# A change to a kernel

A Trainium2 kernel in raw Bass. Each change is traced through the code before it is run; then its result is given, and at the end why.

## The inputs

From the reference program:

~~~python
D_MODEL = 1024
BATCH = 1
SEQ = 512
DEPTH = 1
CHUNK = 64
D_MIX = D_MODEL
HEAD_DIM = 64
ATT_WIDTH = 3 * D_MIX // 8
ATT_HEADS = ATT_WIDTH // HEAD_DIM
ATT_PAST_CHUNKS = 8
ATT_BAND = (ATT_PAST_CHUNKS + 1) * CHUNK
REL_CLIP = 128
ML_WIDTH = 3 * D_MIX // 8
ML_HEADS = ML_WIDTH // HEAD_DIM
CONV_WIDTH = 4
GLA_WIDTH = D_MIX - ATT_WIDTH - ML_WIDTH
GLA_HEADS = 4
GLA_DV = GLA_WIDTH // GLA_HEADS
GLA_DK = GLA_DV // 2
GLA_KW = GLA_HEADS * GLA_DK
GLA_RANK = 16
GLA_TAU = 16.0
IN_SPLITS = (ATT_WIDTH, ATT_WIDTH, ATT_WIDTH, ATT_WIDTH,
             ML_WIDTH, ML_WIDTH, ML_WIDTH, ML_WIDTH, ML_HEADS, ML_HEADS, ML_WIDTH,
             GLA_KW, GLA_KW, GLA_WIDTH, GLA_RANK, GLA_WIDTH)
D_IN = sum(IN_SPLITS)
EPS = 1e-6
NEG = -1e30
DEPTH_2 = 2
MEM_LEN = 256
N_MIXERS = 3
N_MIX_HEADS = 12
MIX_WIDTH = N_MIX_HEADS * HEAD_DIM
N_MEM_HEADS = 4
MEM_WIDTH = N_MEM_HEADS * HEAD_DIM
OUT_WIDTH = MIX_WIDTH + MEM_WIDTH
Q_BLOCK = 128
MLA_Q_RANK = 256
MLA_KV_RANK = 128
def setup_inputs(seed=0):
    out = dict(first_inputs(seed))
    for name, value in second_inputs(seed + 1).items():
        if name != "x":
            out[name + "_2"] = value
    return out
def setup_inputs(seed=0):
    import zlib
    import numpy as np
    out = dict(_drawn_inputs(seed))
    spreads = {}
    factors = {'b_alpha': 3.353,
     'rel_bias': 8.0,
     'mem_norm_2': 8.0,
     'mem_q_gain_2': 8.0,
     'mem_k_gain_2': 8.0,
     'fox_q_gain_2': 3.997,
     'fox_k_gain_2': 4.813,
     'mla_qa_norm_2': 8.0,
     'mla_kva_norm_2': 5.508,
     'mla_q_gain_2': 8.0,
     'mla_k_gain_2': 8.0,
     'ffn_conv_b_2': 5.606}
    for name, (base, spread) in spreads.items():
        noise = np.random.default_rng([zlib.crc32(name.encode()), seed]).standard_normal(out[name].shape)
        drawn = base * np.exp(spread * noise) if base else spread * noise
        out[name] = jnp.asarray(drawn.astype(out[name].dtype))
    for name, factor in factors.items():
        out[name] = (out[name] * factor).astype(out[name].dtype)
    return out
~~~

## The kernel

This version passes the check below. Parts that the changes do not touch are left out, as marked.

~~~python
import itertools
from contextlib import ExitStack, contextmanager
import numpy as np
import concourse.bass as bass
from concourse import mybir
F32 = mybir.dt.float32
F32R = mybir.dt.float32r
BF16 = mybir.dt.bfloat16
I32 = mybir.dt.int32
ALU = mybir.AluOpType
ACT = mybir.ActivationFunctionType
AX = mybir.AxisListType.X
MUL, ADD, SUB, MAX, MIN = ALU.mult, ALU.add, ALU.subtract, ALU.max, ALU.min
P = 128
T = 512
# ... lines 16 to 78 left out
class Signal:
    def __init__(self, K, sem):
        self.K, self.sem, self.n = K, sem, 0
    def up(self, *names, frees=(), by=1):
        self.n += by
        for name in names:
            assert self.K.counting or self.K.value[name] == (self, self.n), name
            self.K.value[name] = (self, self.n)
        for name in frees:
            self.K.freed.setdefault(name, {})[id(self)] = (self, self.n)
        return self.sem, by
    def last(self):
        return self, self.n
class Waits:
    def __init__(self, e, K):
        self.e, self.K, self.seen = e, K, {}
    def wait_ge(self, signal, value):
        if value > self.seen.get(id(signal), 0):
            self.seen[id(signal)] = value
            self.e.wait_ge(signal.sem, value)
class Ring:
    def __init__(self, K, buffers, place=None):
        self.K, self.buffers, self.place, self.n = K, buffers, {} if place is None else place, 0
        K.rings.append(self)
# ... lines 103 to 106 left out
    def go_on_at(self, i):
        self.n = i
    def take(self, q, name):
        b = self.buffers[self.n % len(self.buffers)]
        self.n += 1
        self.place[name] = b
        return b.take(q, name)
    def __getitem__(self, name):
        return self.place.get(name, self.buffers[0]).t
class Buffer:
    def __init__(self, K, t, after=()):
        self.K, self.t, self.after, self.holder = K, t, after, None
    def take(self, q, name):
        if self.holder is not None:
            for signal, value in self.K.freed.get(self.holder, {}).values():
                q.wait_ge(signal, value)
            assert self.K.counting or self.holder in self.K.freed, (self.holder, name)
        else:
            for event in self.after:
                q.wait_ge(*self.K.at(event))
        self.holder = name
        return self.t
class Counted:
    def then_inc(self, sem, by):
        return self
class Counting:
    ins = Counted()
    def wait_ge(self, sem, value):
        pass
# ... lines 136 to 140 left out
class Kernel:
    def at(self, name):
        if self.counting:
            return self.value.get(name, (self.pe, 0))
        return self.value[name]
    def bank(self, name):
        return self.in_bank.get(name, self.RA.buffers[0]).t
# ... lines 148 to 150 left out
    def chunk(self, q, *key):
        i = self.nchunk
        self.nchunk += 1
        if self.counting:
            self.order.append(key)
            self.first_step.append(self.step)
        assert self.order[i] == key
        q.wait_ge(*self.at(("wlo", i)))
        kt, n = CHUNKS[key][3], CHUNKS[key][5]
        hi, lo = (w[i % 3][:, 0:kt * n].rearrange("p (k n) -> p k n", k=kt) for w in (self.whi, self.wlo))
        return i, hi, lo
    def used(self, i):
        if self.counting:
            self.last_step[i] = self.step
        return "wused", i
# ... lines 166 to 208 left out
def mm3(e, o, lh, ll, rh, rl, start, stop):
    e.matmul(o, lh, rh, start=start, stop=False)
    e.matmul(o, lh, rl, start=False, stop=False)
    return e.matmul(o, ll, rh, start=False, stop=stop)
class Parts:
    def __init__(self, gen, hi, lo, base=0):
        self.gen, self.hi, self.lo, self.base = gen, hi, lo, base
def pe_fm(e, q, K, key, x, kt, n, ring=None, rows=P, name=None):
    i, hi, lo = K.chunk(q, *key)
    o = (ring or K.RA).take(q, name or key)[0:rows, 0:n]
    for k in range(kt):
        q.wait_ge(*K.at((x.gen, "hi", k)))
        q.wait_ge(*K.at((x.gen, "lo", k)))
        z = mm3(e, o, hi[:, k, :], lo[:, k, :], x.hi[:, k, 0:n], x.lo[:, k, 0:n], k == 0, k == kt - 1)
    z.then_inc(*K.pe.up(name or key, K.used(i)))
def pe_pair(e, q, K, keys, x, kt, n, ring=None):
# ... lines 225 to 227 left out
        for key, (i, hi, lo), o in zip(keys, two, outs):
# ... lines 229 to 235 left out
def pe_tm(e, q, K, key, g, x, tiles, cols, mid=None):
    outs = []
    i, hi, lo = K.chunk(q, key, g, 0)
    for c in range(tiles):
        outs.append(K.RA.take(q, (key, g, "c", c))[:, 0:cols])
        for k in range(4):
            q.wait_ge(*K.at((x.gen, "hi", k)))
            q.wait_ge(*K.at((x.gen, "lo", k)))
            z = mm3(e, outs[c], x.hi[:, k, c * P:(c + 1) * P], x.lo[:, k, c * P:(c + 1) * P],
                    hi[:, k, :], lo[:, k, :], k == 0, False)
    z.then_inc(*K.pe.up(K.used(i)))
    if mid:
        mid()
    yield
    i, hi, lo = K.chunk(q, key, g, 1)
    for c in range(tiles):
        for k in range(4):
            q.wait_ge(*K.at((x.gen, "hi", k + 4)))
            q.wait_ge(*K.at((x.gen, "lo", k + 4)))
            z = mm3(e, outs[c], x.hi[:, k + 4, c * P:(c + 1) * P], x.lo[:, k + 4, c * P:(c + 1) * P],
                    hi[:, k, :], lo[:, k, :], False, k == 3)
        z.then_inc(*K.pe.up((key, g, "c", c), *([K.used(i)] if c == tiles - 1 else [])))
        yield
def pe_tiles(e, q, K, key, g, x, tiles, cols, extra=None):
    two = [K.chunk(q, key, g, half) for half in range(2)]
    for c in range(tiles):
        b = K.RP.take(q, (key, g, "c", c))
        for k in range(8):
            i, hi, lo = two[k // 4]
            q.wait_ge(*K.at((x.gen, "hi", k)))
            q.wait_ge(*K.at((x.gen, "lo", k)))
            z = mm3(e, b[:, 0:cols], x.hi[:, k, c * P:(c + 1) * P], x.lo[:, k, c * P:(c + 1) * P],
                    hi[:, k % 4, :], lo[:, k % 4, :], k == 0, k == 7)
        z.then_inc(*K.pe.up((key, g, "c", c), *([K.used(i) for i, hi, lo in two] if c == tiles - 1 else [])))
        if extra:
            extra(c)
        yield
def pe_turn(e, q, K, name, src, tiles, ring=None):
# ... lines 274 to 277 left out
def act_hi(e, q, K, name, bank, hi, scale=None):
# ... lines 279 to 284 left out
def dve_lo(e, q, K, name, bank, made, lo, hi, scale=None):
# ... lines 286 to 292 left out
def act_rstd(e, q, K, name, o, i, n, frees=()):
# ... lines 294 to 305 left out
    q.wait_ge(*K.at((name, "sq", tiles - 1, 1)))
# ... lines 307 to 316 left out
    def mset(name, ap, v, after=None):
# ... lines 318 to 344 left out
    e.tensor_copy(K.onesr[:], K.ones[:]).then_inc(*K.dve.up("onesr"))
# ... lines 346 to 584 left out
def dve_den(e, q, K):
# ... lines 586 to 589 left out
    def conv(m):
        b = K.bank(("mqk", m))
        t = K.tmp["cv", m]
        for s in range(1, 4):
            q.wait_ge(*K.at(("cv", m, s - 1)))
            e.scalar_tensor_tensor(out=t[:, s:T], in0=b[:, 0:T - s], scalar=K.col("conv_w", 4 * m + 3 - s), in1=t[:, s:T],
                                   op0=MUL, op1=ADD).then_inc(*K.dve.up(("cv", m, s), frees=[("mqk", m)] * (s == 3)))
# ... lines 597 to 621 left out
    for c in range(4):
# ... lines 623 to 628 left out
        if c == 1:
            dve_log_sigmoid(e, q, K, "fr", K.fr, 6)
            e.tensor_tensor_scan(K.Fsum, ones6, K.fr, 0.0, MUL, ADD).then_inc(*K.dve.up("Fsum"))
# ... lines 632 to 634 left out
        if c == 2:
# ... lines 636 to 638 left out
            e.tensor_tensor(K.em, K.Fsum, K.Am, ADD).then_inc(*K.dve.up("FA"))
# ... lines 640 to 646 left out
    e.tensor_tensor_scan(K.bT[:], K.ones[:, 0:1].to_broadcast([P, T]), al, 0.0, MUL, ADD).then_inc(
# ... lines 648 to 667 left out
    for c in range(4):
# ... lines 669 to 671 left out
        e.tensor_tensor(t, t, K.G[:, c, :], ADD).then_inc(*K.dve.up(("mg", "both", c)))
# ... lines 673 to 699 left out
def pool_den(e, q, K):
# ... lines 701 to 704 left out
    q.wait_ge(*K.pool.last())
    e.memset(K.U[0:64, :, 0:64], NEG).then_inc(*K.pool.up("U"))
    q.wait_ge(*K.pool.last())
    e.memset(K.mva[:, :, :, 64:65], 1.0).then_inc(*K.pool.up("mva1"))
    yield from steps(26)
    for c in range(4):
        q.wait_ge(*K.at("gains1"))
        q.wait_ge(*K.at(("G0", c)))
        q.wait_ge(*K.pool.last())
# ... lines 714 to 716 left out
    for c in range(4):
# ... lines 718 to 720 left out
        q.wait_ge(*K.pool.last())
        e.tensor_tensor(y, y, K.tmp["agt", c][:, 0:384], MUL).then_inc(*K.pool.up(("ya", c), frees=[("agt", c)]))
        yield
    for c in range(4):
        q.wait_ge(*K.at(("gg", "silu", c)))
        q.wait_ge(*K.pool.last())
        e.tensor_tensor(K.gg[:, c, :], K.gg[:, c, :], K.ggn[:], MUL).then_inc(*K.pool.up(("gg", c)))
        yield
def pool_masks(e, q, K):
    q.wait_ge(*K.at(("att", "fin", 2)))
    q.wait_ge(*K.pool.last())
    for i, b in enumerate(K.kl.buffers + K.ql.buffers):
        q.wait_ge(*K.pool.last())
        e.memset(b.t[:], 0.0).then_inc(*K.pool.up("levels0" if i == 3 else ("levels0", i)))
    q.wait_ge(*K.pool.last())
    e.memset(K.msk[:], 0.0).then_inc(*K.pool.up("msk0"))
    for li in range(3, 7):
# ... lines 738 to 740 left out
        q.wait_ge(*K.pool.last())
# ... lines 742 to 749 left out
def sp_again(e, q, K):
    x = K.d["x"].rearrange("a (c p) n -> p (a c) n", p=P)
    mem = K.d["mem_2"].rearrange("a (c p) n -> p (a c) n", p=P)
# ... lines 753 to 759 left out
    q.wait_ge(*K.at(("gl", "O", 3)))
    for c in range(2):
        e.dma_start(K.memt[:, c, :], mem[:, c, :]).then_inc(*K.mem_in[c].up(("mem_in", c), by=16))
    yield
class Head:
    def __init__(self, q, k, v, width, ready, v_ready, causal=False, bias=None, prep=None, low=None, add=None,
                 paired=False):
# ... lines 767 to 773 stand in the diff
        self.items = []
# ... lines 775 to 798 stand in the diff
        at = [(t, A.items[t][1], A.heads[A.items[t][0]], A.n(t), A.S.take(q, (A.name, "S", t))) for t in ts]
        z = {}
        for t, i, H, n, b in at:
            for r in H.ready:
                q.wait_ge(*K.at(r))
# ... lines 804 to 816 left out
        for t, i, H, n, b in at:
            z[t].then_inc(*K.pe.up((A.name, "S", t), frees=H.prep(None) if H.prep and i == 3 else ()))
# ... lines 819 to 821 left out
        q.wait_ge(*K.at((A.name, "P", t)))
        for j in range(n // P):
            z = e.transpose(b[:, j * P:(j + 1) * P], A.P[A.name, "P", t][:, j * P:(j + 1) * P], K.ident[:])
        z.then_inc(*K.pe.up((A.name, "T", t), frees=[(A.name, "P", t)]))
# ... lines 826 to 835 stand in the diff
                q.wait_ge(*K.at(r))
            z = e.matmul(o, A.pt[A.name, "pt", t][:, j * P:(j + 1) * P], A.heads[h].v(j), start=j == 0, stop=j == n // P - 1)
        z.then_inc(*K.pe.up((A.name, "pv", t), frees=[(A.name, "pt", t)]))
    for t in A.steps:
        if A.prep(t):
            for which in ("q", "k"):
                name, src, nz = A.prep(t)(which)
# ... lines 843 to 848 left out
        if 0 <= t < N and A.scored(t):
            score(A.scored(t))
        if 3 <= t <= N + 2:
# ... lines 852 to 862 left out
def act_att(e, q, K, A):
    N = len(A.items)
    def soft(t):
# ... lines 866 to 868 left out
        q.wait_ge(*K.at((A.name, "mx", t)))
        src = A.st[A.name, "s", t] if A.heads[h].bias else K.bank((A.name, "S", t))
        e.activation(p[:, 0:n], src[:, 0:n], ACT.Exp, bias=A.mx[:, h, i:i + 1], accum_out=A.rs[:, h, i:i + 1]).then_inc(
# ... lines 872 to 892 left out
def dve_att(e, q, K, A):
    N = len(A.items)
    def soft(t):
        h, i = A.items[t]
        n, m = A.n(t), A.mx[:, h, i:i + 1]
        if A.heads[h].bias:
            s = A.st.take(q, (A.name, "s", t))
            q.wait_ge(*K.at("U"))
            q.wait_ge(*K.at((A.name, "S", t)))
            e.tensor_tensor_reduce(s[:, 0:n], K.bank((A.name, "S", t))[:, 0:n], A.heads[h].bias(n), 1.0, -3e38, ADD, MAX,
                                   m).then_inc(*K.dve.up((A.name, "mx0", t), frees=[(A.name, "S", t)]))
            q.wait_ge(*K.at((A.name, "mx0", t)))
            e.tensor_scalar(m, m, -1.0, None, MUL).then_inc(*K.dve.up((A.name, "mx", t)))
        else:
            q.wait_ge(*K.at((A.name, "S", t)))
            e.tensor_reduce(m, K.bank((A.name, "S", t))[:, 0:n], AX, MAX, negate=True).then_inc(*K.dve.up((A.name, "mx", t)))
# ... lines 909 to 915 stand in the diff
        q.wait_ge(*K.at((A.name, "rr", p)))
        for i in range(4):
            ov = b[:, :].rearrange("p (h i n) -> p h i n", h=2, i=4)[:, :, i, :]
            e.tensor_tensor(A.out(p, i), ov, rr[:, :, i:i + 1].to_broadcast([P, 2, 64]), MUL).then_inc(
                *K.dve.up((A.name, "fin", p) if i == 3 else (A.name, "fin", p, i), frees=[(A.name, "O", p)] * (i == 3)))
    for t in A.steps:
        if A.prep(t):
            for which in ("q", "k"):
                name, scale, r = A.prep(t)(which + "h")
                hi, lo = K.mring[which][name]
                q.wait_ge(*K.at((name, "hi")))
                e.scalar_tensor_tensor(out=lo[:], in0=K.bank((name, "T"))[0:96, :], scalar=scale, in1=hi[:].bitcast(F32),
                                       op0=MUL, op1=SUB).then_inc(*K.dve.up((name, "lo"), frees=[(name, "T")]))
        if 1 <= t <= N:
            soft(t - 1)
        if A.st is None and 3 <= t <= N + 2:
# ... lines 932 to 939 stand in the diff
            dve_lo(e, q, K, (A.gen, "lo", kt), (A.name, "yT", p), (A.gen, "hi", kt), K.hlo[:, kt, :], K.hhi[:, kt, :])
        yield
def att_heads(K):
    def head(h):
# ... lines 944 to 971 left out
def pe_ml(e, q, K):
    for u in range(ML_STEPS):
# ... lines 974 to 979 left out
        at = [(h, J, K.RS1.take(q, ("ml", "S", h, J))) for h, J in ml_pair(u)]
# ... lines 981 to 986 left out
        if 4 <= u < 16:
# ... lines 988 to 998 left out
            if u % 2 == 1:
                z.then_inc(*K.pe.up(("ml", "O", h), frees=[("ml", "s", h)]))
        yield
def act_ml(e, q, K):
    for u in range(ML_STEPS):
# ... lines 1004 to 1012 left out
        for h in range(6):
            if u == ml_out(h):
                q.wait_ge(*K.at(("ml", "O", h)))
# ... lines 1016 to 1026 left out
def dve_ml(e, q, K):
    for u in range(ML_STEPS):
# ... lines 1029 to 1038 left out
        for h in range(6):
# ... lines 1040 to 1050 left out
            if u == ml_out(h) + 1:
                q.wait_ge(*K.at(("ml", "q", h)))
                e.tensor_reduce(K.small[:, 32 + 4 * h:36 + 4 * h],
                                K.tmp["ml", "q", h][:, 0:256].rearrange("p (i n) -> p i n", i=4),
                                AX, ADD).then_inc(*K.dve.up(("ml", "qsum", h), frees=[("ml", "q", h)]))
# ... lines 1056 to 1065 left out
def pool_ml(e, q, K):
    for u in range(ML_STEPS):
        for h, J in ml_pair(u):
            d = K.dts["ml", "d", h, J][:, 0:P]
            q.wait_ge(*K.at(("ml", "dexp", h, J)))
            q.wait_ge(*K.pool.last())
# ... lines 1072 to 1207 left out
def dve_gla(e, q, K):
# ... lines 1209 to 1230 left out
    def last(i):
# ... lines 1232 to 1302 left out
def act_wo1(e, q, K):
    def square(which, gi, c):
# ... lines 1305 to 1308 left out
        e.activation(t[:, 0:n], K.xt[:, c, g0:g0 + n], ACT.Square,
                     accum_out=K.sqs[:, c, "vw".index(which), gi:gi + 1]).then_inc(
# ... lines 1311 to 1314 left out
    for n, (gi, c) in enumerate(ITEMS):
# ... lines 1316 to 1318 left out
        if gi == 0 and c == 2:
            act_token_squares(e, q, K, "mem", K.memt, 2, 160, "mem_in")
            q.wait_ge(*K.at(("mem", "sum")))
# ... lines 1322 to 1332 left out
    q.wait_ge(*K.at(("wo1", "sums")))
    act_rstd(e, q, K, ("wo1", "r"), K.small[:, 136:140], K.small[:, 128:136:2], D)
    q.wait_ge(*K.at(("wo1", "sums2")))
# ... lines 1336 to 1341 left out
    for i in range(2):
        t = K.tmp.take(q, ("mksq", i))
        q.wait_ge(*K.at(("memk", i)))
        e.activation(t[:, 0:256], K.bank(("memk", i))[:, 0:256], ACT.Square).then_inc(*K.act.up(("mk", "sq", i)))
# ... lines 1346 to 1348 left out
def dve_wo1(e, q, K):
    def gained(gi, c):
# ... lines 1351 to 1353 left out
        q.wait_ge(*K.at(("wo1", "v", gi, c, "sum")))
        e.tensor_tensor(w, w, K.fgr[:, g0:g0 + n], MUL).then_inc(*K.dve.up(("wo1", "w", gi, c)))
# ... lines 1356 to 1358 left out
    for n, (gi, c) in enumerate(ITEMS):
        g0, w = GROUPS[gi]
        q.wait_ge(*K.at(("wo1", gi, "c", c)))
        q.wait_ge(*K.at("x2_in"))
        e.tensor_tensor(K.xt[:, c, g0:g0 + w], K.bank(("wo1", gi, "c", c))[:, 0:w], K.xt[:, c, g0:g0 + w], ADD).then_inc(
# ... lines 1364 to 1383 left out
    r, rs = K.small[:, 136:140], K.small[:, 140:144]
    q.wait_ge(*K.at(("wo1", "w", 2, 3, "sum")))
    e.tensor_reduce(K.small[:, 128:136].rearrange("p (c v) -> p c v", c=4), K.sqs, AX, ADD).then_inc(*K.dve.up(("wo1", "sums")))
    q.wait_ge(*K.at(("wo1", "r")))
    e.tensor_tensor(rs, K.small[:, 129:136:2], r, MUL).then_inc(*K.dve.up(("wo1", "sums1")))
    q.wait_ge(*K.at(("wo1", "sums1")))
    e.tensor_tensor(rs, rs, r, MUL).then_inc(*K.dve.up(("wo1", "sums2")))
    q.wait_ge(*K.at(("wo1", "s")))
    e.tensor_tensor(rs, rs, r, MUL).then_inc(*K.dve.up(("wo1", "rs")))
    yield
    q.wait_ge(*K.at(("wo1", "rs")))
    q.wait_ge(*K.at(("wo1", 2, "c", 3)))
# ... lines 1396 to 1399 left out
    for i in range(2):
        q.wait_ge(*K.at(("mk", "sq", i)))
# ... lines 1402 to 1406 left out
def pool_wo1(e, q, K):
    q.wait_ge(*K.pool.last())
    e.memset(K.sqs, 0.0).then_inc(*K.pool.up("sqs0"))
    yield
def act_square(e, q, K, s, k, parts=None):
    t = K.tmp.take(q, ("sq", s, k))
    q.wait_ge(*K.at(("x", s, k)))
    e.activation(t[:], K.xT[:, k, :], ACT.Square).then_inc(*K.act.up(("sq", s, k)))
    if parts is not None and k < 7:
        act_part(e, q, K, parts, ("sq", s, k))
# ... lines 1417 to 1420 left out
def pool_part(e, q, K, parts, name):
    hi, lo = parts[name, "parts"]
    q.wait_ge(*K.at((name, "hi")))
    q.wait_ge(*K.pool.last())
    e.tensor_tensor(lo[:], K.tmp[name][:], hi[:].bitcast(F32), SUB).then_inc(*K.pool.up((name, "lo"), frees=[name]))
def pe_sum_parts(e, q, K, parts, name, o, w, start, stop, made):
    hi, lo = parts[name, "parts"]
    q.wait_ge(*K.at((name, "lo")))
    e.matmul(o, w[:], hi[:], start=start, stop=False)
    e.matmul(o, w[:], lo[:], start=False, stop=stop).then_inc(*K.pe.up(made, frees=[(name, "parts")]))
def pe_sum_whole(e, q, K, s, k):
    q.wait_ge(*K.at("ones"))
    q.wait_ge(*K.at(("sq", s, k)))
    e.matmul(K.bank(("stat", s))[:], K.ones[:], K.tmp["sq", s, k][:], start=k == 0, stop=k == 7).then_inc(
# ... lines 1435 to 1438 left out
def act_norm(e, q, K, s, gen):
    rb = K.hold.take(q, ("rb", s))
    q.wait_ge(*K.at(("sum", s, 7)))
    act_rstd(e, q, K, ("rb", s), rb[:], K.bank(("stat", s))[:], D, frees=[("stat", s)])
    for k in range(8):
        q.wait_ge(*K.at((gen, "n", k)))
        e.copy(K.hhi[:, k, :], K.tmpd[gen, k][:]).then_inc(*K.act.up((gen, "hi", k)))
    yield
def dve_norm(e, q, K, s, gen, gname, g0):
    for k in range(8):
        t = K.tmpd.take(q, (gen, k))
        q.wait_ge(*K.at(("rb", s)))
        e.scalar_tensor_tensor(out=t[:], in0=K.xT[:, k, :], scalar=K.col(gname, g0 + k), in1=K.hold["rb", s][:], op0=MUL,
                               op1=MUL).then_inc(*K.dve.up((gen, "n", k), frees=[("rb", s)] * (k == 7)))
        if k % 2 == 0:
            q.wait_ge(*K.at((gen, "hi", k)))
# ... lines 1455 to 1457 left out
def pool_norm(e, q, K, gen):
    for k in range(1, 8, 2):
        q.wait_ge(*K.at((gen, "hi", k)))
        q.wait_ge(*K.pool.last())
        e.tensor_tensor(K.hlo[:, k, :], K.tmpd[gen, k][:], K.hhi[:, k, :].bitcast(F32), SUB).then_inc(
# ... lines 1463 to 1471 left out
def pe_fox(e, q, K):
    x = Parts("h2", K.hhi, K.hlo)
    def sums(j):
        o = K.RA.take(q, ("fs", j))
        q.wait_ge(*K.at("blkr"))
        pe_sum_parts(e, q, K, K.sq0, ("fsq", j), o[:], K.blkr, True, True, ("fs", j))
    pe_fm(e, q, K, ("ff", 0), x, 8, T)
    b = K.RA.take(q, "mksum")
    q.wait_ge(*K.at("blk"))
    for i in range(2):
        q.wait_ge(*K.at(("mk", "sq", i)))
# ... lines 1483 to 1485 left out
    pe_fm(e, q, K, ("fm", 0), x, 8, T)
    yield
    for j in range(1, 14):
        pe_fm(e, q, K, FOX_JOBS[j], x, 8, T)
        sums(j - 1)
        if j < 9:
            q.wait_ge(*K.at(("x1", 3)))
# ... lines 1493 to 1499 stand in the diff
        q.wait_ge(*K.at(FOX_JOBS[j]))
        e.activation(t[:], K.bank(FOX_JOBS[j])[:], ACT.Square).then_inc(*K.act.up(("fsq", j)))
        act_part(e, q, K, K.sq0, ("fsq", j))
    def norm(j):
# ... lines 1504 to 1506 left out
        hi, lo, g = fox_out(K, j)
        if lo is not None:
# ... lines 1509 to 1535 left out
def dve_fox(e, q, K):
    def norm(j):
        hi, lo, g = fox_out(K, j)
# ... lines 1539 to 1559 left out
    e.tensor_tensor_scan(K.cum[:], K.ones[0:12, 0:1].to_broadcast([12, T]), K.fpre[:], 0.0, MUL, ADD).then_inc(*K.dve.up("cum"))
# ... lines 1561 to 1592 left out
def pool_fox(e, q, K):
    def low(j):
        hi, lo, g = fox_out(K, j)
        if lo is not None:
            q.wait_ge(*K.at(("fh", j)))
            q.wait_ge(*K.pool.last())
            e.tensor_tensor(lo, K.tmp["fr", j][:], hi.bitcast(F32), SUB).then_inc(*K.pool.up(("fl", j), frees=[("fr", j)]))
    yield
    q.wait_ge(*K.pool.last())
# ... lines 1602 to 1616 left out
def fox_heads(K):
    def head(h):
        hf, m = half(h), h // 2
        return Head(lambda i: K.fqh[hf, m, i * P:(i + 1) * P], lambda n: K.fkh[hf, m, 0:n],
                    lambda j: K.fv[:, j, h * 64:(h + 1) * 64], lambda i: P * (i + 1),
                    [("fh", 2 + m), ("fl", 2 + m), ("fh", 8 + m), ("fl", 8 + m), ("cb", 64), "selb"],
                    lambda j: [("fv", j, h // 6)], True,
# ... lines 1624 to 1653 stand in the diff
    up, down, (ahi, alo, cr) = f"up{l}", f"down{l}", K.ff[l]
    pe_pair(e, q, K, [(up, 0), (up, 22)], x, 8, T)
    yield
    for hv in range(2):
        for ct in range(11):
            ch = 11 * hv + ct
            if ch:
                pe_fm(e, q, K, (up, ch), x, 8, T)
            yield
            if ch:
                pe_fm(e, q, K, (up, 22 + ch), x, 8, T)
            yield
        yield
        if hv == 1 and l == 0:
            K.STAT.take(q, ("stat", 2))
        for m in range(8):
# ... lines 1670 to 1675 left out
            z.then_inc(*K.pe.up((down, hv, m), K.used(i)))
# ... lines 1677 to 1688 left out
    up, down, (ahi, alo, cr) = f"up{l}", f"down{l}", K.ff[l]
# ... lines 1690 to 1736 left out
def dve_ffn(e, q, K, l):
    up, down, (ahi, alo, cr) = f"up{l}", f"down{l}", K.ff[l]
    def conv(key, ch):
        b, t = K.bank(key), cr[key, "cr"]
        for s in (1, 2):
            q.wait_ge(*K.at((key, f"c{s - 1}")))
            e.scalar_tensor_tensor(out=t[:, s:T], in0=b[:, 0:T - s], scalar=K.col(f"cw{l}", 3 * ch + 2 - s), in1=t[:, s:T],
                                   op0=MUL, op1=ADD).then_inc(*K.dve.up((key, f"c{s}"), frees=[key] * (s == 2)))
# ... lines 1745 to 1749 left out
    for hv in range(2):
# ... lines 1751 to 1759 left out
        for m in range(8):
            q.wait_ge(*K.at((down, hv, m)))
            done = (("x", "half", l, m), ("x", 2, m) if l == 0 else ("x", "out", m))[hv]
            if hv:
                q.wait_ge(*K.at(("x", "half", l, m)))
            e.tensor_tensor(K.xT[:, m, :], K.bank((down, hv, m))[:], K.xT[:, m, :], ADD).then_inc(
# ... lines 1766 to 1772 left out
def pool_ffn(e, q, K, l):
    up, down, (ahi, alo, cr) = f"up{l}", f"down{l}", K.ff[l]
    def mult(ch):
# ... lines 1776 to 1778 left out
        q.wait_ge(*K.pool.last())
        e.tensor_tensor(g[:], g[:], v[:], MUL).then_inc(*K.pool.up(("gated", l, ch), frees=[((up, 22 + ch), "cr")]))
    def low(hv, ct):
        g = cr[(up, 11 * hv + ct), "cr"]
        q.wait_ge(*K.at(("ahi", l, hv, ct)))
        q.wait_ge(*K.pool.last())
# ... lines 1785 to 1825 left out
def pool_rope(e, q, K):
    inv = np.float32(10000.0) ** (-np.arange(0, 32, 2, dtype=np.float32) / np.float32(32))
    for j in range(16):
        q.wait_ge(*K.pool.last())
        e.memset(K.ivf[:, j:j + 1], float(np.float32(inv[j]))).then_inc(*K.pool.up("ivf" if j == 15 else ("ivf", j)))
def dve_rope(e, q, K):
# ... lines 1832 to 1835 left out
    def done(name):
        return K.dve.up(("rope", name))
# ... lines 1838 to 1867 left out
def pe_lat(e, q, K):
    x = Parts("h3", K.hhi, K.hlo)
    def sums(name, j, start, stop, take):
        if take:
            K.RO.take(q, name)
        q.wait_ge(*K.at(("lsq", j)))
        z = e.matmul(K.bank(name)[:], K.ones[:], K.tmp["lsq", j][:], start=start, stop=stop)
        z.then_inc(*K.pe.up(name if stop else (name, j), frees=[("lsq", j)]))
# ... lines 1876 to 1936 left out
def dve_lat(e, q, K):
# ... lines 1938 to 1968 left out
    e.tensor_tensor(x2, t4[2], t4[3], ADD).then_inc(*K.dve.up("krr"))
# ... lines 1970 to 1977 left out
def pe_group(e, q, K, j, ring, last_norm=False):
    hi, lo = K.lhi, K.llo
    for c in range(4):
# ... lines 1981 to 1987 left out
        z.then_inc(*K.pe.up(("gq", j, c), *([K.used(i)] if c == 3 else [])))
# ... lines 1989 to 1991 left out
    for c in range(4):
# ... lines 1993 to 1996 left out
        mm3(e, b[:], hi[:, 2, c * P:(c + 1) * P], lo[:, 2, c * P:(c + 1) * P], wh[:, 0, :], wl[:, 0, :], True,
            True).then_inc(*K.pe.up(("gkv", j, c), *([K.used(i)] if c == 3 else [])))
# ... lines 1999 to 2001 left out
def act_group(e, q, K, j, last_norm=False):
# ... lines 2003 to 2006 left out
    def square(name, x, c):
        t = K.tmp.take(q, (name, j, c, "sq"))
        e.activation(t[:, 0:384], x[:, c].rearrange("p h n -> p (h n)"), ACT.Square).then_inc(*K.act.up((name, j, c, "sq")))
    def rstd(name, r):
        q.wait_ge(*K.at((name, j, 3, "sum")))
# ... lines 2012 to 2050 left out
def dve_group(e, q, K, j, last_norm=False):
# ... lines 2052 to 2056 left out
    def sums(name, r, c):
        q.wait_ge(*K.at((name, j, c, "sq")))
        e.tensor_reduce(r[:, 4 * c:4 * c + 4], K.tmp[name, j, c, "sq"][:, 0:384].rearrange("p (h n) -> p h n", h=4), AX,
                        ADD).then_inc(*K.dve.up((name, j, c, "sum"), frees=[(name, j, c, "sq")]))
# ... lines 2061 to 2078 left out
def pool_group(e, q, K, j, last_norm=False):
# ... lines 2080 to 2087 left out
    def scale(name, x, r):
        s = x[:].rearrange("p c h n -> p (c h) n")
        q.wait_ge(*K.at((name, j, "r")))
        q.wait_ge(*K.pool.last())
        e.tensor_tensor(s, s, r.unsqueeze(2).to_broadcast([P, 16, 96]), MUL).then_inc(*K.pool.up((name, j, "normed")))
    q.wait_ge(*K.at("krr"))
    q.wait_ge(*K.pool.last())
# ... lines 2095 to 2101 left out
    q.wait_ge(*K.pool.last())
    e.tensor_tensor(r4[0], x1, cb, MUL).then_inc(*K.pool.up(("turn", j, 0)))
    q.wait_ge(*K.pool.last())
    e.tensor_tensor(r4[1], x2, sb, MUL).then_inc(*K.pool.up(("turn", j, 1)))
    yield
    q.wait_ge(*K.pool.last())
    e.tensor_tensor(r4[2], x1, sb, MUL).then_inc(*K.pool.up(("turn", j, 2)))
    q.wait_ge(*K.pool.last())
# ... lines 2110 to 2112 left out
    q.wait_ge(*K.pool.last())
    e.tensor_tensor(x1, r4[0], r4[1], SUB).then_inc(*K.pool.up(("turn", j, 4)))
    q.wait_ge(*K.pool.last())
    e.tensor_tensor(x2, r4[2], r4[3], ADD).then_inc(*K.pool.up(("qrope", j)))
# ... lines 2117 to 2125 left out
def mla_heads(K):
    def head(h):
        j = h // 4
        def prep(which):
# ... lines 2130 to 2138 left out
        return Head(lambda i: part("q", 0)[:, i * P:(i + 1) * P], lambda n: part("k", 0)[:, 0:n],
                    lambda s: K.vts[j][:, s, h % 4, :], lambda i: P * (i + 1),
                    [(("mq", h), "lo"), (("mk", h), "lo")], lambda s: [("vz", j, 3)], True, prep=prep,
                    low=lambda i, n: (part("q", 1)[:, i * P:(i + 1) * P], part("k", 1)[:, 0:n]))
    return [head(h) for h in range(12)]
def weave(*parts):
    at = [((i + 0.5) / n, k, name) for k, (name, n) in enumerate(parts) for i in range(n)]
    return [name for _, _, name in sorted(at)]
def schedule():
    out = ["init"] + ["x"] * 2 + ["den"] * 4 + ["den", "att", "att"] * 17
    ml = weave(("ml", 18), ("den", 14))
# ... lines 2150 to 2157 stand in the diff
        for s in range(n):
# ... lines 2159 to 2167 stand in the diff
DENSE = list(itertools.accumulate(range(len(SCHEDULE)), lambda last, g: last if SCHEDULE[g] in CORES else g))
def run(e, q, K, signal, stages, ahead=None, behind=None):
    begun = {}
    for g, name in enumerate(SCHEDULE):
        K.step = g
        if name[0:3] == "bar":
            if signal:
                K.value[name, id(signal)] = (signal, signal.n)
            if signal is not K.pe:
# ... lines 2177 to 2191 left out
    K.nchunk = 0
# ... lines 2193 to 2203 left out
    K.nhi = 0
# ... lines 2205 to 2216 left out
    K.nlo = 0
# ... lines 2218 to 2241 left out
    K.nload = 0
# ... lines 2243 to 2248 left out
def memory(nc, K, ctx):
    def sb(name, shape, dt=F32, scope=ctx):
        return scope.enter_context(nc.sbuf_tensor(name, shape, dt))
# ... lines 2252 to 2263 left out
    K.in_bank = {}
    K.RA, K.STAT = Ring(K, banks[0:7], K.in_bank), Ring(K, banks[7:8], K.in_bank)
    K.RS, K.RT, K.RO = (Ring(K, b, K.in_bank) for b in (banks[0:4], banks[4:6], banks[6:8]))
    K.RS1, K.RT1, K.RO1 = (Ring(K, b, K.in_bank) for b in (banks[0:3], banks[3:5], banks[5:6]))
    K.RS2, K.RT2, K.RO2, K.RO0 = (Ring(K, b, K.in_bank) for b in (banks[0:2], banks[2:4], banks[4:6], banks[4:5]))
    K.RG, K.RP = (Ring(K, b, K.in_bank) for b in (banks[0:6], banks[6:8]))
    K.ident, K.identb, K.maskb = sb("ident", [P, P]), sb("identb", [P, P], BF16), sb("maskb", [P, P], BF16)
    K.zerob = sb("zerob", [P, P], BF16)
    K.ones, K.blk = sb("ones", [P, P]), sb("blk", [P, P])
    K.onesr, K.blkr = sb("onesr", [P, P], F32R), sb("blkr", [P, P], F32R)
    K.epsc, K.vc, K.small = sb("epsc", [P, 1]), sb("vc", [P, NVEC]), sb("small", [P, 256])
    K.sqs = K.small[:, 96:128].rearrange("p (c v g) -> p c v g", c=4, v=2)
    K.fb, K.sinT, K.cosT = sb("fb", [12, 1]), sb("sinT", [P, 4, 16]), sb("cosT", [P, 4, 16])
    K.gs, K.selb, K.gs1, K.gq96 = sb("gs", [P, 4]), sb("selb", [P, 12], BF16), sb("gs1", [P, 1]), sb("gq96", [96, 2])
    ctx.enter_context(nc.sbuf_tensor("phase", [P, 96], F32, align_bytes=512))
    K.stage = [sb(f"wstage{i}", [P, CAP]) for i in range(3)]
    K.whi = [sb(f"whi{i}", [P, CAP], F32R) for i in range(3)]
    K.wlo = [sb(f"wlo{i}", [P, CAP], F32R) for i in range(3)]
    K.hhi, K.hlo, K.xT = sb("hhi", [P, 8, T], F32R), sb("hlo", [P, 8, T], F32R), sb("xT", [P, 8, T])
    K.tmp = ring("tmp", 5, [P, T])
    K.tmpd = Ring(K, [Buffer(K, b.t) for b in K.tmp.buffers[3:5]])
    K.hold = ring("hold", 1, [P, T])
    K.kmn, K.kmg, K.vmem = sb("kmn", [P, 2, 256]), sb("kmg", [P, 2, 256]), sb("vmem", [P, 2, 256])
    K.yt = K.xT[:].rearrange("p a b -> p (a b)").rearrange("p (c n) -> p c n", c=4)
    K.fr = K.hold.buffers[0].t[0:6, :]
    K.Fsum = K.em = K.kmg[0:6].rearrange("p a b -> p (a b)")
    with above(0) as s:
        K.bT, K.gts, K.aj = sb("bT", [P, T], scope=s), sb("gts", [70, T], scope=s), sb("aj", [6, T], scope=s)
        K.Am = K.gts[64:70, :]
        K.gml, K.ggn, K.wal = sb("gml", [P, 384], scope=s), sb("ggn", [P, 256], scope=s), sb("wal", [48, P], scope=s)
        K.bg, K.acol, K.ecol = sb("bg", [12, 1], scope=s), sb("acol", [P, 4, 6], scope=s), sb("ecol", [P, 4, 6], scope=s)
        K.mden, K.nref = sb("mden", [P, 6, 4], scope=s), sb("nref", [P, 3], scope=s)
        mx, rs = sb("att_mx", [P, 6, 4], scope=s), sb("att_rs", [P, 6, 4], scope=s)
    with above(10240) as s:
        K.mva, K.cqk, K.G = sb("mva", [P, 4, 6, 65], scope=s), sb("cqk", [P, 6, T], scope=s), sb("G", [P, 4, 384], scope=s)
    with above(10240) as s:
        K.mh, K.ml = sb("mh", [P, 8, 256], F32R, s), sb("ml", [P, 8, 256], F32R, s)
        K.memt = sb("memt", [P, 2, D], scope=s)
    with above(10240) as s:
        K.ATT, K.gg = sb("ATT", [P, 4, 4, P], scope=s), sb("gg", [P, 4, 256], scope=s)
        K.AXT = [sb(f"AX{J}", [P, 4, (3 - J) * P], scope=s) for J in range(3)]
    with above(35328) as s:
        K.aqh, K.aql, K.akh, K.akl = (sb(n, [P, 3, T], F32R, s) for n in ("aqh", "aql", "akh", "akl"))
        K.av, K.U = sb("av", [P, 4, 384], scope=s), sb("U", [P, 6, 512], scope=s)
        K.att = Attention("att", att_heads(K), (K.RS2, K.RT2, K.RO2), ring("att_P", 3, [P, T], s), ring("att_pt", 3, [P, T], s),
                          ring("att_s", 2, [P, T], s), mx, rs,
                          lambda p, i: K.yt[:, i, p * P:(p + 1) * P].rearrange("p (h n) -> p h n", h=2))
    with above(35328) as s:
        K.dts, K.scs, K.hm = ring("dt", 3, [P, T], s), ring("scm", 4, [P, 1280], s), sb("hm", [P, 4, 6, 64], scope=s)
        K.kl, K.ql, K.lt = ring("kl", 2, [P, T], s, ["levels0"]), ring("ql", 2, [P, T], s, ["levels0"]), ring("lt", 3, [P, T], s)
        K.qlp, K.ltp = Ring(K, K.ql.buffers[::-1], K.ql.place), Ring(K, K.lt.buffers, K.lt.place)
# ... lines 2315 to 2325 left out
    with ExitStack() as s:
        K.fqh, K.fql, K.fkh, K.fkl = (sb(n, [P, 6, T], F32R, s) for n in ("fqh", "fql", "fkh", "fkl"))
        K.fv, late = sb("fv", [P, 4, 768], scope=s), ("x1T", 7)
        y = ring("y0_", 2, [P, 4, P], s, [late])
        pt = ring("fox_pt", 1, [P, T], s, [late])
# ... lines 2331 to 2333 left out
        with ExitStack() as s2:
            K.sq0 = pairs("sq0", 2, [P, T], s2)
        with ExitStack() as s2:
            with ExitStack() as s3:
# ... lines 2338 to 2344 stand in the diff
            ahi, alo = sb(f"ahi{l}", [P, 11, T], F32R, s), sb(f"alo{l}", [P, 11, T], F32R, s)
            cr = ring(f"cr{l}_", 4, [P, T], s)
            if l == 0:
                K.posi, K.posf, K.ivf = sb("posi", [P, 4], I32, s), sb("posf", [P, 4], scope=s), sb("ivf", [P, 16], scope=s)
# ... lines 2349 to 2355 left out
    with ExitStack() as s:
# ... lines 2357 to 2367 left out
        with ExitStack() as s2:
            pt = ring("mla_pt", 3, [P, T], s2)
# ... lines 2370 to 2460 left out
~~~

## The check

Each version is built for the chip and then run in the instruction-level simulator with its race detector on. The run must end, and the outputs must be finite and agree with the reference within bounds. A version can fail by a data race, a semaphore race, a deadlock, NaN or inf, wrong values, a read of memory that it has not written, or a refusal by the build. The simulator fills memory that was never written with NaN and refuses most reads of bytes that still belong to an earlier tile. The race detector takes semaphore waits and drains, with what follows from them, as order. Queue order serves between TensorE's matmuls and transposes, except in the row-tile case below; on another engine it does not order a compute instruction's write after an earlier compute instruction's read, whatever the distance. It also counts as data races, when nothing orders them, two engines on one PSUM bank and 32-partition quadrant, reads included; two matmuls from different row tiles of one tiling mode into one bank and quadrant; and two Pool instructions in which different Q7 cores both read or both write the same 16 partitions, the cores being counted from each operand's start partition. A wait on an engine's compute instruction covers its earlier compute instructions. Most reads of SBUF or PSUM bytes last written under another tensor's name are refused, padding included.

## Change 1, to the kernel above

~~~diff
--- before.py
+++ after.py
@@ -767,7 +767,7 @@
         self.q, self.k, self.v, self.width, self.ready, self.v_ready = q, k, v, width, ready, v_ready
         self.causal, self.bias, self.prep, self.low, self.add, self.paired = causal, bias, prep, low, add, paired
 class Attention:
-    def __init__(self, name, heads, rings, P, pt, st, mx, rs, out, gen=None, y=None):
+    def __init__(self, name, heads, rings, P, pt, st, mx, rs, out, gen=None, y=None, given=None):
         self.name, self.heads, self.pt, self.st, self.mx, self.rs = name, heads, pt, st, mx, rs
         self.out, self.gen, self.y, self.P = out, gen, y, P
         self.S, self.T, self.O = rings
@@ -775,24 +775,30 @@
         for h in range(0, len(heads), 2):
             order = [(i, s) for i in range(4) for s in range(2)] if heads[h].paired else [(i, s) for s in range(2) for i in range(4)]
             self.items += [(h + s, i) for i, s in order]
+        if given:
+            assert sorted(given) == sorted(self.items)
+            self.items = given
+        self.first = {h: min(t for t, item in enumerate(self.items) if item[0] == h) for h in range(len(heads))}
+        self.begin = {min(self.first[h], self.first[h + 1]): h // 2 for h in range(0, len(heads), 2)}
+        self.last = [max(t for t, item in enumerate(self.items) if item[0] // 2 == p) for p in range(len(heads) // 2)]
+        self.given = given
         self.steps = range(-2, len(self.items) + 8)
     def n(self, t):
         h, i = self.items[t]
         return self.heads[h].width(i)
     def scored(self, t):
         if self.heads[self.items[t][0]].paired:
-            return [t, t + 1] if t % 2 == 0 else []
+            return [t, t + 1] if self.items[t][0] % 2 == 0 else []
         return [t]
     def prep(self, t):
-        h = (t + 2) // 4
-        if (t + 2) % 4 == 0 and h < len(self.heads) and self.heads[h].prep is not None:
-            return self.heads[h].prep
+        for h, t0 in self.first.items():
+            if t + 2 == t0:
+                return self.heads[h].prep
         return None
+    def done(self, t):
+        return self.last.index(t) if t in self.last else None
     def post(self, t):
-        p = (t - 14) // 8
-        if self.gen and t >= 14 and (t - 14) % 8 == 0 and p < len(self.heads) // 2:
-            return p
-        return None
+        return self.done(t - 7) if self.gen else None
 def pe_att(e, q, K, A):
     N = len(A.items)
     def score(ts):
@@ -826,10 +832,12 @@
     def pv(t):
         h, i = A.items[t]
         n = A.n(t)
-        if t % 8 == 0:
-            A.O.take(q, (A.name, "O", t // 8))
+        if t in A.begin:
+            if A.given:
+                A.O.go_on_at(0 if h < 4 else 1)
+            A.O.take(q, (A.name, "O", h // 2))
         at = ((h % 2) * 4 + i) * 64
-        o = K.bank((A.name, "O", t // 8))[:, at:at + 64]
+        o = K.bank((A.name, "O", h // 2))[:, at:at + 64]
         q.wait_ge(*K.at((A.name, "pt", t)))
         for j in range(n // P):
             for r in A.heads[h].v_ready(j):
@@ -909,7 +917,7 @@
     def finish(p):
         b = K.bank((A.name, "O", p))
         rr = A.rs[:, 2 * p:2 * p + 2, :]
-        q.wait_ge(*K.at((A.name, "pv", 8 * p + 7)))
+        q.wait_ge(*K.at((A.name, "pv", A.last[p])))
         e.reciprocal(rr, rr).then_inc(*K.dve.up((A.name, "rr", p)))
         if A.y is not None:
             A.y.take(q, (A.name, "y", p))
@@ -932,8 +940,8 @@
             n = A.n(t - 3)
             o = A.pt.take(q, (A.name, "pt", t - 3))
             dve_evac(e, q, K, (A.name, "pt", t - 3), (A.name, "T", t - 3), o[:, 0:n], K.bank((A.name, "T", t - 3))[:, 0:n])
-        if 5 <= t <= N + 4 and (t - 5) % 8 == 7:
-            finish((t - 5) // 8)
+        if A.done(t - 5) is not None:
+            finish(A.done(t - 5))
         p = A.post(t)
         if p is not None:
             kt = (p + 6) % 8
@@ -1493,7 +1501,7 @@
             pe_turn(e, q, K, ("x1T", j - 1), lambda c: K.x1[:, c, (j - 1) * P:j * P], 4)
         yield
     yield from pe_tm(e, q, K, "fv", 0, x, 4, 384, lambda: sums(13))
-    yield from pe_tm(e, q, K, "fv", 1, x, 4, 384)
+    yield from pe_tiles(e, q, K, "fv", 1, x, 4, 384)
 def act_fox(e, q, K):
     def square(j):
         t = K.tmp.take(q, ("fsq", j))
@@ -1624,30 +1632,72 @@
                     low=lambda i, n: (K.fql[hf, m, i * P:(i + 1) * P], K.fkl[hf, m, 0:n]),
                     add=lambda n: (K.selb[0:76, h:h + 1].to_broadcast([76, P]), K.cb[0:76, 0:n]), paired=True)
     return [head(h) for h in range(12)]
+def fox_order():
+    mem = [[(h + s, i) for s in range(2)] for h in (0, 2) for i in range(4)]
+    out = []
+    for h in range(4, 16, 2):
+        for i in range(4):
+            if i == 0 or (i == 2 and h < 8):
+                out += mem.pop(0)
+            out += [(h, i), (h + 1, i)]
+    return out
+LATE = 5
 def pe_out(e, q, K, l):
     x = Parts(f"o{l}", K.hhi, K.hlo)
     s = 1 + 2 * l
-    K.STAT.take(q, ("stat", s))
-    for m in range(8):
-        pe_fm(e, q, K, (f"wo{l}", m), x, 8, T)
-        if m:
-            pe_sum_parts(e, q, K, K.sqo[l], ("sq", s, m - 1), K.bank(("stat", s))[:], K.onesr, m == 1, False, ("sum", s, m - 1))
-        yield
+    early = [k for k in range(8) if k != LATE]
+    def begin(m):
+        return (m, *K.chunk(q, f"wo{l}", m), K.RA.take(q, (f"wo{l}", m)))
+    def products(tile, ks, first=False, last=False):
+        m, i, hi, lo, b = tile
+        for k in ks:
+            q.wait_ge(*K.at((x.gen, "hi", k)))
+            q.wait_ge(*K.at((x.gen, "lo", k)))
+            z = mm3(e, b[:], hi[:, k, :], lo[:, k, :], x.hi[:, k, :], x.lo[:, k, :], first and k == ks[0], last and k == ks[-1])
+        if last:
+            z.then_inc(*K.pe.up((f"wo{l}", m), K.used(i)))
+    def sums(m):
+        if m == 0:
+            K.STAT.take(q, ("stat", s))
+        pe_sum_parts(e, q, K, K.sqo[l], ("sq", s, m), K.bank(("stat", s))[:], K.onesr, m == 0, False, ("sum", s, m))
+    K.RA.go_on_at(0)
+    t0 = begin(0)
+    products(t0, early, first=True)
+    yield
+    t1 = begin(1)
+    products(t1, early[0:4], first=True)
+    products(t0, [LATE], last=True)
+    products(t1, early[4:] + [LATE], last=True)
+    yield
+    for m in range(2, 8):
+        t = begin(m)
+        products(t, range(4), first=True)
+        if m == 2:
+            sums(0)
+        products(t, range(4, 8), last=True)
+        sums(m - 1)
+        yield
+def out_steps():
+    return [()] + [(0, 1)] + [(m,) for m in range(2, 8)]
 def act_out(e, q, K, l):
-    for m in range(8):
-        act_square(e, q, K, 1 + 2 * l, m, K.sqo[l])
+    for ms in out_steps():
+        for m in ms:
+            act_square(e, q, K, 1 + 2 * l, m, K.sqo[l])
         yield
 def dve_out(e, q, K, l):
-    for m in range(8):
-        q.wait_ge(*K.at((f"wo{l}", m)))
-        if l == 0:
-            q.wait_ge(*K.at(("x", 0, m)))
-        e.tensor_tensor(K.xT[:, m, :], K.bank((f"wo{l}", m))[:], K.xT[:, m, :], ADD).then_inc(
-            *K.dve.up(("x", 1 + 2 * l, m), frees=[(f"wo{l}", m)]))
+    for ms in out_steps():
+        for m in ms:
+            q.wait_ge(*K.at((f"wo{l}", m)))
+            if l == 0:
+                q.wait_ge(*K.at(("x", 0, m)))
+            e.tensor_tensor(K.xT[:, m, :], K.bank((f"wo{l}", m))[:], K.xT[:, m, :], ADD).then_inc(
+                *K.dve.up(("x", 1 + 2 * l, m), frees=[(f"wo{l}", m)]))
         yield
 def pool_out(e, q, K, l):
-    for m in range(7):
-        pool_part(e, q, K, K.sqo[l], ("sq", 1 + 2 * l, m))
+    for ms in out_steps():
+        for m in ms:
+            if m < 7:
+                pool_part(e, q, K, K.sqo[l], ("sq", 1 + 2 * l, m))
         yield
 def pe_ffn(e, q, K, l):
     x = Parts(f"f{l}", K.hhi, K.hlo)
@@ -2150,8 +2200,9 @@
     for i in range(4):
         ml.insert([k for k, name in enumerate(ml) if name == "ml"][13 + i], "masks")
     out += ml + ["again", "den"] + weave(("gla", 15), ("den", 7)) + ["den", "gla", "again"]
-    out += ["wo1"] * 19 + ["fox", "bar4"] + ["fox"] * 25 + ["foxatt"] * 74
-    out += ["out0"] * 8 + ["bar5", "norm1"] + ["ffn0"] * 63 + ["norm2", "bar6"]
+    out += ["wo1"] * 19 + ["fox", "bar4"] + ["fox"] * 19
+    out += ["fox", "foxatt", "foxatt"] * 5 + ["foxatt"] * 61
+    out += ["out0"] + ["foxatt"] * 3 + ["out0"] * 7 + ["bar5", "norm1"] + ["ffn0"] * 63 + ["norm2", "bar6"]
     out += ["lat"] * 5 + ["group0"] * 8
     side = {}
     for t0, n, name in ((-1, 9, "group0"), (7, 17, "group1")):
@@ -2159,9 +2210,9 @@
             side.setdefault(t0 + s, []).append(name)
     for s in range(17):
         side.setdefault(27 + (s // 2 if s < 8 else s - 4), []).append("group2")
-    for t in range(-2, 72):
+    for t in range(-2, 69):
         out += ["mlaatt"] + side.get(t, [])
-    out += ["out1"] * 8 + ["bar7", "norm3"] + ["ffn1"] * 64
+    out += ["out1"] + ["mlaatt"] * 3 + ["out1"] * 7 + ["bar7", "norm3"] + ["ffn1"] * 64
     return out
 SCHEDULE = schedule()
 CORES = {"att", "ml", "gla", "masks", "again"}
@@ -2338,7 +2389,7 @@
                 pt.buffers += ring("fox_pt1", 2, [P, T], s3, [("fs", 13)]).buffers
                 K.foxatt = Attention("fox", mem_heads(K, 0, K.mqT) + fox_heads(K), (K.RS, K.RT, K.RO), K.tmp, pt, None, sb("fox_mx", [P, 16, 4], scope=s3),
                                      sb("fox_rs", [P, 16, 4], scope=s3),
-                                     lambda p, i: y["fox", "y", p][:, i, :].rearrange("p (h n) -> p h n", h=2), "o0", y)
+                                     lambda p, i: y["fox", "y", p][:, i, :].rearrange("p (h n) -> p h n", h=2), "o0", y, fox_order())
             K.sqo = [pairs("sq2", 1, [P, T], s2, [("fox", "pv", 63), ("fox", "fin", 7)])]
     def feed_forward(l):
         with ExitStack() as s:
~~~

### Trace

1. Hunks in order.
- `Attention` gains `given`, `first`, `begin`, `last`; `scored`, `prep`, `post` use them, and `done` is new.
- `pv` takes its O bank at `A.begin`, with `go_on_at` when an order is given.
- `finish` waits on `A.last[p]` and is triggered by `done(t - 5)`.
- `fv` group 1 moves from `pe_tm` (RA) to `pe_tiles` (RP, banks 6 and 7).
- `fox_order`, `LATE` and a new `pe_out` with two open tiles; `act_out`, `dve_out`, `pool_out` follow `out_steps`.
- The schedule weaves `fox` with `foxatt`, and `out0`/`out1` with the attention tails.
- `K.foxatt` receives `fox_order()`.

2. Is the order a permutation? `mem` holds 8 pairs. Heads 4 and 6 pop two each, and 8, 10, 12, 14 pop one each, which makes 8. Length is 16 + 48 = 64, so `sorted(given) == sorted(self.items)` holds. Positions: mem pair 0 at t=0,6,12,18 (last 19); mem pair 1 at 24,34,44,54 (last 55). Fox pairs 2 to 7 begin at 2,14,26,36,46,56 and end at 11,23,33,43,53,63. `(h,i)` and `(h+1,i)` always adjoin, so `[t, t + 1] if ...[0] % 2 == 0` scores each pair once.

3. Are the other attentions altered? With no order given, unpaired `first[h]` = 4h, `begin` = 8p, `last` = 8p+7. `prep` fires at t = 4h-2, `finish` at 8p+12 and `post` at 8p+14, as the removed arithmetic did. Paired items alternate heads, so head parity equals t parity.

4. O banks: `go_on_at(0 if h < 4 else 1)` puts mem in bank 6 and fox in bank 7.
- Bank 7: pair 2 ends at t=11 and pair 3 begins at 14. `A.O.take` waits on the freed ("O",2), signalled by DVE's last `fin`. That fin needs only pv 11, earlier on PE.
- Middle trip: 33 then 36. Last: 53 then 56.
- Bank 6: 19 then 24.

No pair overlaps its predecessor, and DVE's read and PE's rewrite are ordered by the take. pv groups in a bank run one at a time on separate 64-column ranges. The PSUM page says `first_mm` clears bits and not data, so finished columns survive another group's start.

5. Posts: `kt = (p + 6) % 8` gives pair 7 to kt 5, equal to `LATE`. `post` falls at last+7: steps 18 (p2), 26 (p0), 30, 40, 50, 60 (p6), 62 (p1), 70 (p7). `y.take` happens at last+5: 58 for p6, 60 for p1, 68 for p7. Two y buffers hold at most p6 and p1 together, and p1's slot was p5's, posted at 50. The seven early parts all have posts by step 62.

6. Schedule counts. foxatt: 10 + 61 + 3 = 74, as `range(-2, 72)` needs. mlaatt: 71 + 3 = 74. Each out has 1 + 7 = 8; `pe_out` yields 1 + 1 + 6, `out_steps` has 8 entries. fox falls from 26 to 25 turns. PE yields are now 2 + 13 + 5 + 4 = 24, so PE fits. The bodies of `act_fox`, `dve_fox` and `pool_fox` and the end of `run` are left out, so their turn counts cannot be formed; the printed lines show no failure there.

7. `pe_tiles` for fv 1: chunk keys ("fv",1,0) and ("fv",1,1) match those `pe_tm` used, and bank names ("fv",1,"c",c) are the same. RP places through `K.in_bank`, so the evacuation's lookup would find the new bank. Two chunks occupy two of three weight slots; both are released on tile 3. Tiles c0..c3 fall in PE turns 21 to 24, c3 after foxatt step 3.

8. Does the weave make a cycle? Scores use RS (banks 0 to 3), transposes RT (4 and 5), tiles 6 and 7, so the pending fv tiles and the first scores do not share banks. Earlier RA holders are awaited by the common `Buffer.take`. The first `pv(0)` takes bank 6, whose fv tile must be evacuated. The transposes of early items precede it on PE, and the fox evacuations stand before foxatt 6 on their engines. Fox heads' `ready` names, such as ("cb",64), are fox results; their exact turns are in left-out lines. The visible dependences do not close a cycle.

9. Do the attention buffers allow early use? `fox_pt1` waits ("fs",13), PE turn 16. The mx and rs tiles lie in the sq0 scope; the first mx write waits S(0), which PE issues after fs 13, and a wait on PE covers earlier PE instructions. Score exponentials and fox squares share `K.tmp`, whose takes wait for the previous holder. Later writes of `hhi` for o0 wait on yT, after the last h2 matmul on PE; the TensorE page has matmuls complete in program order.

10. `pe_out`, first trips. Out turn 0 follows foxatt step 68. `K.RA.go_on_at(0)` makes tile 0 take bank 0 and wait for its S holder; scores ended at 63. Products for k = 0,1,2,3,4,6,7 start at k=0 without stop. Steps 69 to 71 then make kt 5. Does pair 7's yT transpose need bank 0, held until LATE arrives? That would be a cycle. The ring for yT is in left-out lines. With RT it is bank 4 or 5. With RS, counting from zero, 64 + 7 takes give bank 3. Neither is bank 0.

11. Turn 1: t1 takes bank 1, adds 0 to 3, t0 closes with [5], t1 closes with [4,6,7,5]. Each tile gets one start, one stop, eight k. Separate banks keep the open groups' bits apart. The `("wo", m)` signal and `used` are raised once each. Tiles 2 to 7 use banks 2,3,4,5,6,0; the last waits for tile 0's freeing by `dve_out`.

12. Sums: m=2 issues sums(0) and sums(1), then 2 to 6; part 7 remains for the norm. STAT is taken at sums(0) from bank 7, freed by fin 7. The single sqo pair: part 1 waits for the release by sums(0), which PE issues before sums(1). PE reaches sums(0) after closing both tiles, so act, pool and dve can finish square 0. No cycle. sqo's `after` events, pv 63 and fin 7, are still the last pv and the last finish, so the pt, mx and rs bytes are idle.

13. act, dve and pool have an empty first out turn, so none waits on wo before making kt 5. In turn 1 they run m=0,1, matching PE.

14. Weighing: slots, counts, groups and banks close. The riskiest new access is tile 0's open accumulation in bank 0 across the last three attention steps; `K.RA.go_on_at(0)` with `[LATE]` closing after them settles it, as far as printed lines reach. Residual doubt lies in the hidden fox turns (25 against 26) and the yT ring. The forecast is a pass.

Verdict before the run: it passes the check (chance of passing: 77 in 100).

### Result

The version passed the check. It also gave the right result on a Trainium2 chip.

## Why change 1 passed

A near version deadlocked:

~~~text
DeadlockException: Deadlock detected!
simulate(): machine quiescent with 42 timeline(s) still parked — deadlock:
  core 0 I-12056: parked on SemWait { wait: SyncWait { sync_type: semaphore, id: 100, ant_name: Some("product"), wait_mode: sem_ge_imm, wait_value: Some(349), wait_reg: None }, receive_overhead_ns: 11 }
  core 0 I-13949: parked on SemWait { wait: SyncWait { sync_type: semaphore, id: 101, ant_name: Some("scalar_made"), wait_mode: sem_ge_imm, wait_value: Some(523), wait_reg: None }, receive_overhead_ns: 8 }
[cut]
~~~

From that version to this one:

~~~diff
--- before.py
+++ after.py
@@ -782,4 +782,5 @@
         self.begin = {min(self.first[h], self.first[h + 1]): h // 2 for h in range(0, len(heads), 2)}
         self.last = [max(t for t, item in enumerate(self.items) if item[0] // 2 == p) for p in range(len(heads) // 2)]
+        self.given = given
         self.steps = range(-2, len(self.items) + 8)
     def n(self, t):
@@ -833,4 +834,6 @@
         n = A.n(t)
         if t in A.begin:
+            if A.given:
+                A.O.go_on_at(0 if h < 4 else 1)
             A.O.take(q, (A.name, "O", h // 2))
         at = ((h % 2) * 4 + i) * 64
~~~

The weakest place is the output bank of the interleaved order. Pair 0's items are t = 0, 6, 12, 18 with their partners, so its bank stays in use until item 19. Pair 2 begins at 2 and ends at 11; pair 3 begins at 14.

`A.O.go_on_at(0 if h < 4 else 1)` puts both memory pairs in bank 6 and all fox pairs in bank 7. Each `take` then follows a pair whose last item was already multiplied: 11 before 14, 19 before 24, 53 before 56.

The near version lacks that line, so the two-bank ring alternates. The third take, pair 3 at item 14, gets pair 0's bank. `Buffer.take` waits for the release by pair 0's `finish`, which waits on `("pv", A.last[p])`, item 19. TensorE would issue item 19 only after item 14, so the wait closes a cycle.

The message shows parked waits on `product` and `scalar_made`, but names no bank or pair and is cut. That these are engines behind TensorE's stalled take is likely. The two versions differ only in these lines. The rule comes from the code: a take waits for its holder's release, on a queue issued in order. The chip run of this version gave the right result; no chip run of the near version is shown.

The trace in hindsight. The forecast was right. Step 2's positions and step 4's bank split decided it: 11 before 14, 33 before 36, 19 before 24. Step 4 did not follow what alternation would do at item 14, and step 14 named tile 0's open accumulation as riskiest instead.

Step 9 is loose: "lie in the sq0 scope". The printed `sb("fox_mx", ..., scope=s3)` sits in a later sibling of the scope that holds `K.sq0`; it may reuse those bytes. The closing by the wait stands. Step 1 is wrong to list `scored` among the users of the new fields: its new line tests `self.items[t][0] % 2 == 0` and reads none of `given`, `first`, `begin` and `last`.

The recounted positions of step 2 and posts of step 5 agree. Steps 6, 8 and 10 rested on left-out lines: fox turns on the other engines, evacuation turns and the yT ring. The pass settles that these do not break this version.

To carry over. When items of an in-order queue are interleaved over a ring of PSUM banks, list each holder's first and last item in the new order, and check that every take waits for a release whose producer is issued before that take.
